# Two-layer modulated block: attention, pooling, convolution, gated feed-forward with split-precision matmuls

A Trainium2 kernel in raw Bass, and a series of changes to it. Each change is traced through the code, then its result is given.

SP streams weight slabs into the two slots of `raw`, ACT copies each slab into one of the four slots of `wh`, Pool writes the remainder `raw - wh` to `wl`, and PE multiplies with three products per block: high by high, high by low and low by high. The counts `w_loaded`, `rounded`, `split` and `used` order that chain, and a load from slab `RAW` on waits for the `split` of the slab two earlier. Around it, ACT squares `x`, Pool adds the squares in pairs, PE sums them, and DVE forms variances, modulation dots and normalised tiles. Most other dependencies between engines are named marks: `up` records a tally value at a producer and `seen` waits for it, with the values taken from a first build. Each of the two layers runs the projections, the attention, pooling and convolution branches, the output projection and a feed-forward in three groups.

## The inputs

The reference program's inputs, by name, type and shape:

~~~text
x: float32 [1, 512, 1024]
c: float32 [1, 1024]
ctx: float32 [1, 256, 1024]
c_ctx: float32 [1024]
w_ada: float32 [2, 1024, 6144]
b_ada: float32 [2, 6144]
g_pre1: float32 [2, 1024]
g_post1: float32 [2, 1024]
g_pre2: float32 [2, 1024]
g_post2: float32 [2, 1024]
w_in: float32 [2, 1024, 5376]
q_norm: float32 [2, 64]
k_norm: float32 [2, 64]
w_attn_o: float32 [2, 512, 1024]
pool_w: float32 [2, 4, 128, 128]
pool_scale: float32 [2, 512]
w_pool_o: float32 [2, 512, 1024]
conv_dw: float32 [2, 31, 512]
conv_b: float32 [2, 512]
conv_ln_g: float32 [2, 512]
conv_ln_b: float32 [2, 512]
w_conv_o: float32 [2, 512, 1024]
w_out: float32 [2, 1024, 1024]
w_ffn_in: float32 [2, 1024, 5632]
w_ffn_out: float32 [2, 2816, 1024]
~~~

## The kernel

This version passes the check below. Parts that the changes do not touch are left out, as marked.

~~~python
from contextlib import ExitStack, contextmanager
import numpy as np
import concourse.bass as bass
from concourse import mybir
F32 = mybir.dt.float32
F32R = mybir.dt.float32r
ACT = mybir.ActivationFunctionType
ALU = mybir.AluOpType
AX = mybir.AxisListType
P = 128
D = 1024
KT = D // P
CTX, LAT = 256, 512
T = CTX + LAT
LAYERS = 2
HD = 64
HEADS = 8
KV = 2
EPS = 1e-6
BR = 4
TAPS = 31
HALF = TAPS // 2
WIN = (2, 4, 8, 16)
D_FF = 2816
FT = D_FF // P
GROUPS = (8, 8, 6)
RING = 4
RAW = 2
ADA = 48
S_KV, S_Q, S_CONV, S_P0, S_POOL, S_P1, S_P2, S_OUT, S_FF = 0, 4, 8, 16, 32, 40, 56, 72, 80
FF_IN, FF_OUT = [], []
# ... lines 32 to 36 left out
SLABS = _s
POOL_ORDER = (("u", 3), ("u", 2), ("w", 3), ("u", 1), ("w", 2), ("u", 0), ("w", 1), ("w", 0))
ADA_PE, ADA_START = KT, 2 * KT
ADA_SLOTS = 6
ADA_STEPS = {}
for _ly, _phase, _first, _width, _steps in (
        (0, "p1", S_P1, 2, KT), (0, "out", S_OUT, 1, KT - 2), (0, "ffo0", FF_OUT[0], 1, KT),
        (0, "ffo1", FF_OUT[1], 1, KT), (1, "p1", SLABS + S_P1, 2, KT), (1, "out", SLABS + S_OUT, 1, 2)):
    for _j in range(_steps):
        ADA_STEPS[(_ly, _phase, _j)] = (ADA_START + 2 * len(ADA_STEPS), _first + _width * _j)
assert ADA_START + 2 * len(ADA_STEPS) == LAYERS * ADA
V_BADA, V_GPRE1, V_GPOST1, V_GPRE2, V_GPOST2 = 0, 48, 56, 64, 72
V_QN, V_KN, V_PS, V_DW = 80, 81, 82, 86
V_CB = V_DW + BR * TAPS
V_LG, V_LB = V_CB + BR, V_CB + 2 * BR
NV = V_LB + BR
C_ID, C_ONE, C_BLK, C_ROT, C_EDGE, C_COS, C_SIN = 0, 128, 256, 384, 512, 576, 576 + T
NC = C_SIN + T
TT = T // P
TOK = {"post1": 0, "post2": 0, "pre1": TT, "pre2": TT, "conv": 2 * TT, "k": 3 * TT, "q": 5 * TT}
NTOK = 5 * TT + TT * HEADS
GC, GL = HALF, HALF + CTX + HALF
GW = GL + LAT + HALF
CW = GW - 2 * HALF
UC, UL = 8, 8 + CTX + 8
UW = UL + LAT + 8
# ... lines 63 to 71 left out
def build(nc, io, known):
    noted, strides = {}, {}
    old_marks, old_strides = known
    class Tally:
        def __init__(self, name):
            self.name, self.sem, self.n = name, ctx.enter_context(nc.semaphore(name)), 0
            self.start, self.key, self.i = None, None, None
            tallies[name] = self
        def up(self, *name):
            self.n += 1
            if name:
                assert name not in noted, name
                noted[name] = (self.name, self.n, self.key)
            return self.sem, 1
        def ago(self, back=0):
            v = self.n - back
            if self.key is None:
                return self.sem, max(v, 1)
            return self.sem, self.i * old_strides.get((self.key, self.name), 0) + max(v, 1)
    tallies = {}
    def seen(*name, i=None, back=0):
        if name not in old_marks:
            assert not old_marks, name
            return tallies["rounded"].sem, 1
        tally, value, key = old_marks[name]
        if key is None or i is None:
            assert key is None or back == 0, name
            return tallies[tally].sem, value
        stride = old_strides[(key, tally)]
        return tallies[tally].sem, i * stride + (value - back * stride)
# ... lines 102 to 117 left out
    with ctx:
        def sb(name, shape, dt=F32):
            return ctx.enter_context(nc.sbuf_tensor(name, [P] + shape, dt))
        def overlay(name, size, *layouts):
            out = []
            for layout in layouts:
                with ExitStack() as open_:
                    for n, shape, dt in layout:
                        out.append(open_.enter_context(nc.sbuf_tensor(n, [P] + shape, dt)))
            sb(name, [size // 4])
            return out
# ... lines 129 to 159 left out
        const = sb("const", [NC])
        vec = sb("vec", [LAYERS, NV])
        cvec, silu_c = sb("cvec", [KT, 2]), sb("silu_c", [KT, 2])
        c_row = sb("c_row", [2, D])
        mod = sb("mod", [LAYERS, ADA, 2])
        gain = sb("gain", [LAYERS, 4, KT, 2])
        ust = sb("unit_stats", [4, 8])
        token_rs = sb("token_rs", [NTOK])
        ps = ctx.enter_context(nc.psum_tensor("ps", [P, 8, 512], F32))
        psf = ps[:].rearrange("p b n -> p (b n)")
        A = [psf[:, 0:1024], psf[:, 1024:2048]]
        B = psf[:, 2048:3072]
        O = psf[:, 3072:3584]
        DD = psf[:, 3584:4096]
        OD = psf[:, 3072:4096]
        def token_sum(kind, c, n):
            c += 2048 if kind in ("post1", "post2", "conv") else 3072
            return psf[:, c:c + n]
# ... lines 178 to 180 left out
        def sem(name):
            return ctx.enter_context(nc.semaphore(name))
# ... lines 183 to 185 left out
        const_loaded, c_row_loaded, x_stored, out_stored = (
            sem(n) for n in ("const_loaded", "c_row_loaded", "x_stored", "out_stored"))
        x_loaded = [sem(f"x_loaded{k}") for k in range(KT)]
        rounded, split, used = Tally("rounded"), sem("split"), sem("used")
        ada_sum = Tally("ada_sum")
# ... lines 191 to 200 left out
        def lo_of(ly):
            return 0 if ly == 0 else CTX
        def chunks(lo):
            return ([(0, CTX, 1)] if lo == 0 else []) + [(CTX, T, 0)]
        def at(w, c0, c1):
            return w[:, 256 + c0:256 + c1]
        def units(ly):
            out, b = [], 0
            for h in range(HEADS):
                for q0, nq, nk in ([(CTX, 4, T)] + ([(0, 2, CTX)] if ly == 0 else [])):
                    out += [(h, q0, nk, q, nq, b) for q in range(nq)]
                    b += 1
            return out
        def first_tile(n):
            return n // 2 + ADA_PE * (n % 2)
# ... lines 216 to 224 left out
        def q_scale(unit):
            h, q0, nk, q, nq, b = unit
            c = TOK["q"] + (q0 // P + q) * HEADS + h
            return token_rs[:, c:c + 1]
        pool_adds, pool_lows = (1, 4), (1, 3, 5)
        def square(k):
            return ns[:, (0, 1, 4, 5)[k % 4]]
        def norm_tile(n):
            return ns[:, (2, 3, 6)[n % 3]]
        block = ctx.enter_context(nc.Block())
        @block.sync
        def _(sp):
            eng_name[id(sp)] = "sp"
            total = LAYERS * SLABS
            def load(s, blocks, i=None):
                if s >= RAW or i is not None:
                    sp.wait_ge(split, s - RAW + 1 if i is None else i * RING + (s - RAW + 1))
                src = io["w"][s] if i is None else io["w"][bass.ds(i * RING + s, 1)].rearrange(
                    "a p n -> (a p) n")
                sp.dma_start(raw[:, s % RAW, 0:blocks * P], src[:, 0:blocks * P]).then_inc(
                    w_loaded[s % RAW], 16)
            def load_ada(k):
                if k >= ADA_START + 2:
                    sp.wait_ge(*seen("ada", k - 2))
                sp.dma_start(ada_raw[:, k % 2, :], io["ada"][k // ADA, k % ADA]).then_inc(ada_loaded[k % 2], 16)
            def load_run(a, b):
                s = a
                while s < b:
                    pat = [slab_blocks((s + k) % SLABS) for k in range(RING)]
                    n = 0
                    while s % RING == 0 and s + RING * (n + 1) <= b and pat == [
                            slab_blocks((s + RING * n + k) % SLABS) for k in range(RING)]:
                        n += 1
                    if n >= 2 and s >= RAW:
                        with sp.Fori(0, n) as i:
                            for k in range(RING):
                                load(s + k, pat[k], i)
                        s += RING * n
                    else:
                        load(s, pat[0])
                        s += 1
            sp.dma_start(c_row[:], io["c_row"]).then_inc(c_row_loaded, 16)
            load(0, KT)
            load(1, KT)
            for n in range(ADA_START):
                if n == ADA_START // 2:
                    load(2, 4)
                    load(3, 4)
                if n >= ADA_SLOTS:
                    sp.wait_ge(*seen("ada", first_tile(n - ADA_SLOTS)))
                sp.dma_start(ada_first[:, n % ADA_SLOTS, :], io["ada"][0, first_tile(n)]).then_inc(
                    ada_first_loaded[n % ADA_SLOTS], 16)
            at_s = RING
            for k, slab in ADA_STEPS.values():
                stop = min(slab + RING + 1, total)
                load_run(at_s, stop)
                at_s = stop
                load_ada(k)
                load_ada(k + 1)
            load_run(at_s, total)
        @block.gpsimd
        def _(pool):
            eng_name[id(pool)] = "pool"
            def split_slab(s, i=None):
                pool.wait_ge(rounded.sem, s + 1 if i is None else i * RING + (s + 1))
                nc.gpsimd.tensor_tensor(wl[:, s % RING, :], raw[:, s % RAW, :], wh[:, s % RING, :],
                                        ALU.subtract).then_inc(split, 1)
            def split_run(a, b):
                n = (b - a) // RING
                if n:
                    with pool.Fori(0, n) as i:
                        for k in range(RING):
                            split_slab(a + k, i)
                for s in range(a + RING * n, b):
                    split_slab(s)
            def add_squares(ly, st, lo, k):
                pool.wait_ge(*seen("sq", ly, st, k))
                pool.wait_ge(*seen("sq", ly, st, k - 1))
                nc.gpsimd.tensor_tensor(square(k - 1)[:, lo:T], square(k - 1)[:, lo:T], square(k)[:, lo:T],
                                        ALU.add).then_inc(*pool_norm.up("sq2", ly, st, k - 1))
            def residual(ly, st, lo, reload, nxt=None):
                for k in range(KT):
                    if k in pool_adds:
                        if reload:
                            pool.wait_ge(x_loaded[k], reload)
                        pool.wait_ge(*seen("rt", ly, st, k))
                        nc.gpsimd.tensor_tensor(x[:, k, lo:T], x[:, k, lo:T], norm_tile(k)[:, lo:T], ALU.add).then_inc(
                            *pool_norm.up("x", ly, st, k))
                    if k % 2 and nxt:
                        add_squares(*nxt, lo, k)
            def lows(ly, st, lo):
                for k in pool_lows:
                    pool.wait_ge(*seen("hh", ly, st, k))
                    nc.gpsimd.tensor_tensor(hl[:, k, lo:T], norm_tile(k)[:, lo:T], hh[:, k, lo:T],
                                            ALU.subtract).then_inc(*pool_norm.up("hl", ly, st, k))
            split_run(0, 2)
            for k in range(1, KT, 2):
                add_squares(0, "pre1", 0, k)
            split_run(2, RING)
            lows(0, "pre1", 0)
            at_s = RING
            for ly in range(LAYERS):
                lo = lo_of(ly)
                stop = ly * SLABS + S_FF + RING - 1
                split_run(at_s, stop)
                residual(ly, "post1", lo, 16 * (ly + 2), (ly, "pre2"))
                lows(ly, "pre2", lo)
                at_s = min((ly + 1) * SLABS + RING, LAYERS * SLABS)
                split_run(stop, at_s)
                residual(ly, "post2", lo, None, (1, "pre1") if ly == 0 else None)
                if ly == 0:
                    lows(1, "pre1", 0)
        @block.tensor
        def _(pe):
            eng_name[id(pe)] = "pe"
            last_use = {}
            def take(w, *name):
                if w in last_use:
                    pe.wait_ge(*seen("free", *last_use[w]))
                last_use[w] = name
            def gemm(out, slabs, xh, xl, cols, i=None, k_ready=None, start_k=0, n_k=None):
                kt = 0
                n_k = sum(nb for _, nb in slabs)
                for s, nb in slabs:
                    pe.wait_ge(split, s + 1 if i is None else i * RING + (s + 1))
                    for b in range(nb):
                        if k_ready is not None:
                            pe.wait_ge(*k_ready(kt))
                        for n, (w, m) in enumerate(((wh, xh), (wh, xl), (wl, xh))):
                            for c0, c1, _ in cols:
                                ins = nc.tensor.matmul(
                                    at(out, c0, c1), w[:, s % RING, b * P:(b + 1) * P], m[:, kt, c0:c1],
                                    start=(kt == 0 and n == 0), stop=(kt == n_k - 1 and n == 2))
                        kt += 1
                    ins.then_inc(used, 1)
            def gemm_pair(outs, slabs, k_ready, cols, i=None):
                n_k, kt = sum(nb for _, _, nb in slabs), 0
                for sa, sb, nb in slabs:
                    pe.wait_ge(split, sb + 1 if i is None else i * RING + (sb + 1))
                    for b in range(nb):
                        pe.wait_ge(*k_ready(kt))
                        for out, s in zip(outs, (sa, sb)):
                            for n, (w, m) in enumerate(((wh, hh), (wh, hl), (wl, hh))):
                                for c0, c1, _ in cols:
                                    ins = nc.tensor.matmul(
                                        at(out, c0, c1), w[:, s % RING, b * P:(b + 1) * P], m[:, kt, c0:c1],
                                        start=(kt == 0 and n == 0), stop=(kt == n_k - 1 and n == 2))
                            if b == nb - 1:
                                ins.then_inc(used, 1)
                        kt += 1
# ... lines 375 to 382 left out
            def sums(mat, src, cols, need, *name, w="B"):
                take(w, *name)
                pe.wait_ge(*seen(*need))
                for c0, c1, _ in cols:
                    ins = nc.tensor.matmul(at(B if w == "B" else OD, c0, c1), mat, src(c0, c1), start=True, stop=True)
                ins.then_inc(*pe_done.up(*name))
            def token_sums(src, lo, kind, start=True, stop=True):
                for t in range(lo // P, TT):
                    first, last = t == lo // P, t == TT - 1
                    ins = nc.tensor.matmul(token_sum(kind, TOK[kind] + t, 1), src[:, t * P:(t + 1) * P], ones[:, 0:1],
                                           start=start and first, stop=stop and last)
                return ins
            def head_sums(src, lo, col, per_tile):
                for t in range(lo // P, TT):
                    c = col + t * per_tile
                    ins = nc.tensor.matmul(token_sum("q", c, 2), src[:, t * P:(t + 1) * P],
                                           blk[:, 0:P:HD], start=True, stop=True)
                return ins
# ... lines 401 to 411 left out
            def square_sum(ly, st, lo, k):
                pe.wait_ge(*seen("sq2", ly, st, k))
                ins = token_sums(square(k), lo, st, start=(k == 0), stop=(k == KT - 2))
                ins.then_inc(*pe_done.up("sqsum", ly, st, k))
                noted[("stat", ly, st)] = noted[("sqsum", ly, st, k)]
            def t_cols(t):
                return lambda c0, c1: t[:, c0:c1]
            pe.wait_ge(const_loaded, 16 * 3)
            pe.wait_ge(*seen("silu"))
            for k in range(0, KT, 2):
                shift_tile(k)
                shift_tile(k + 1)
                square_sum(0, "pre1", 0, k)
            pe.wait_ge(*seen("free", "ada", 0, 0))
            for ly in range(LAYERS):
                s0 = ly * SLABS
                lo = lo_of(ly)
                cols, full = chunks(lo), chunks(0)
                def pre_ready(k):
                    return seen("hl", ly, "pre1", k)
                if ly:
                    for k in range(0, KT, 2):
                        square_sum(ly, "pre1", 0, k)
                spread(0, "pre1", ly, "pre1")
                tiles = ["k", "v", "q0", "q1", "q2", "q3"]
                def finish(n):
# ... lines 438 to 490 left out
                def values(u, part, parts):
                    h, q0, nk, q, nq, b = us[u]
                    if b == 0 and part == 0:
                        take("OD", "pvs", ly)
                        del last_use["OD"]
                    if part == 0:
                        take("O", "pv", ly, b)
                        if b == 0:
                            pe.wait_ge(*seen("tile", ly, "v"))
                        pe.wait_ge(*seen("free", "pt", ly, u))
                    ph, pl = ((pt0h, pt0l), (pt1h, pt1l))[b % 2]
                    d0 = HD * (h // 4)
                    share = nk // P // parts
                    for k in range(part * share, (part + 1) * share):
                        for n, (v, p) in enumerate(((vh, ph), (vh, pl), (vl, ph))):
                            ins = nc.tensor.matmul(O[0:HD, 0:nq * P], v[:, k, d0:d0 + HD], p[:, k, 0:nq * P],
                                                   start=(k == 0 and n == 0), stop=(k == nk // P - 1 and n == 2))
                    if part == parts - 1:
                        ins.then_inc(*pe_done.up("pv", ly, b))
# ... lines 510 to 545 left out
                for n, (kind, g) in enumerate(POOL_ORDER):
# ... lines 547 to 550 left out
                    else:
                        take(1, "pout", ly, g)
                        gemm(A[1], [(s, 1)], dh[:].rearrange("p (a t) -> p a t", a=1),
                             dl[:].rearrange("p (a t) -> p a t", a=1), cols,
                             k_ready=lambda k: seen("dl", ly, g))
                for j in range(KT):
                    if j == 2:
                        sums(ones, lambda c0, c1: cacc[:, 0, c0:c1], cols, ("cysum", ly), "cmu", ly)
                    if j == 4:
                        pe.wait_ge(*seen("cqsum", ly))
# ... lines 561 to 563 left out
                    take(0, "gate", ly, 1, j)
                    branch(1, yph, ypl, j, ready=(lambda k: seen("ypl", ly, k)) if j == 0 else None)
                branch_loop(2, ych, ycl, seen("ycl", ly, BR - 1))
                pe.wait_ge(*seen("free", "gate", ly, 2, 1, i=KT // 2 - 1))
                pe.wait_ge(*seen("free", "value", ly, 2, 1, i=KT // 2 - 1))
                del last_use[0], last_use[1]
                for j in range(KT):
                    take(j % 2, "out", ly, j)
                    gemm(A[j % 2], [(s0 + S_OUT + j, 8)], mh, ml, cols,
                         k_ready=(lambda k: seen("ml", ly, k % 2, i=k // 2)) if j == 0 else None)
                pe.wait_ge(*seen("ysum", ly, "post1"))
                token_sums(t3, lo, "post1").then_inc(*pe_done.up("stat", ly, "post1"))
# ... lines 576 to 582 left out
                for g, nf in enumerate(GROUPS):
# ... lines 584 to 594 left out
                    if g == 0:
                        ff_in(0, lambda k: seen("hl", ly, "pre2", k))
                    with repeat(pe, nf // 2 - (g == 0), ly, "ffin", g) as i:
                        ff_in(i + 1 if g == 0 else i)
# ... lines 599 to 601 left out
                    for j in range(KT):
                        take(j % 2, "ffo", ly, g, j)
                        gemm(A[j % 2], [(s + j, nf)], midh, midl, cols,
                             k_ready=(lambda k: seen("midl", ly, g, k % 2, i=k // 2)) if j == 0 else None)
                    for k in range(2):
                        pe.wait_ge(*seen("free", *last_use.pop(k)))
# ... lines 608 to 611 left out
        def _(act):
            eng_name[id(act)] = "act"
            nxt = [0]
            total = LAYERS * SLABS
            def round_slab(s, i=None):
                nb = slab_blocks(s % SLABS) if s >= RING else 8
                if i is None:
                    act.wait_ge(w_loaded[s % RAW], 16 * (s // RAW + 1))
# ... lines 620 to 624 left out
                nc.scalar.activation(wh[:, s % RING, 0:nb * P], raw[:, s % RAW, 0:nb * P],
                                     ACT.Copy).then_inc(*rounded.up())
            def rounds(s):
                while nxt[0] <= min(s, total - 1):
                    round_slab(nxt[0])
                    nxt[0] += 1
            def result_of(s, i=None):
                if i is None:
                    rounds(s + RING - 1)
                else:
                    round_slab(s + RING - 1, i)
                act.wait_ge(used, s + 1 if i is None else i * RING + (s + 1))
            def sq_in(st, lo, x_ready, store=False):
                for k in range(KT):
                    act.wait_ge(*x_ready(k))
                    if store:
                        act.dma_start(io["xs"][:, k, :], x[:, k, :]).then_inc(x_stored, 16)
                    if k >= 4:
                        act.wait_ge(*seen("sqsum", *st, k // 2 * 2 - 4))
                    nc.scalar.activation(square(k)[:, lo:T], x[:, k, lo:T],
                                         ACT.Square).then_inc(*act_tmp.up("sq", *st, k))
            def root(kind, n, *name, scale=1.0):
                act.wait_ge(*seen("var", *name))
                buf = token_rs[:, TOK[kind]:TOK[kind] + n]
                nc.scalar.activation(buf, buf, ACT.Sqrt, scale=scale).then_inc(*act_tmp.up("rs", *name))
            def h_high(ly, st, lo, shift):
                for k in range(KT):
                    act.wait_ge(*seen("t", ly, st, k))
                    t = norm_tile(k)
                    for c0, c1, s in chunks(lo):
                        ins = nc.scalar.activation(t[:, c0:c1] if k in pool_lows else hh[:, k, c0:c1], t[:, c0:c1],
                                                   ACT.Identity, bias=mod[:, ly, shift + k, s:s + 1])
                        if k in pool_lows:
                            ins.then_inc(*act_tmp.up())
                    if k in pool_lows:
                        act.wait_ge(*act_tmp.ago())
                        ins = nc.scalar.activation(hh[:, k, lo:T], t[:, lo:T], ACT.Copy)
                    ins.then_inc(*act_hi.up("hh", ly, st, k))
            act.dma_start(cvec[:], io["c"]).then_inc(const_loaded, 16)
            act.dma_start(vec[:], io["vec"]).then_inc(const_loaded, 16)
            act.dma_start(const[:], io["const"]).then_inc(const_loaded, 16)
            for k in range(KT):
                act.dma_start(x[:, k, :], io["x"][:, k, :]).then_inc(x_loaded[k], 16)
            act.wait_ge(const_loaded, 16 * 3)
            nc.scalar.activation(silu_c[:], cvec[:], ACT.Tanh, scale=0.5).then_inc(*act_tmp.up("ctanh"))
            act.wait_ge(c_row_loaded, 16)
            for n in range(2):
                nc.scalar.activation(psf[:, 1024 * n:1024 * (n + 1)], c_row[:, n, :], ACT.Tanh, scale=0.5).then_inc(
                    *act_tmp.up("c_tanh", n))
            for ly in range(LAYERS):
                s0 = ly * SLABS
                lo = lo_of(ly)
                cols, full = chunks(lo), chunks(0)
                if ly == 0:
                    rounds(1)
                    sq_in((0, "pre1"), 0, lambda k: (x_loaded[k], 16))
                    rounds(RING - 1)
                root("pre1", TT, ly, "pre1")
                h_high(ly, "pre1", 0, 0)
                prev = None
                for n, name in enumerate(["k", "v", "q0", "q1", "q2", "q3"]):
                    w, l0 = A[n % 2], (0 if name in "kv" else lo)
                    result_of(s0 + (S_KV + 2, S_KV + 3, S_Q, S_Q + 1, S_Q + 2, S_Q + 3)[n])
                    if prev:
                        act.wait_ge(*seen("tile", ly, prev))
                    if name == "v":
                        nc.scalar.activation(t1[:, 0:T], at(w, 0, T), ACT.Copy).then_inc(
                            *act_out.up("free", "gemm", ly, name))
                        noted[("vcopy", ly)] = noted[("free", "gemm", ly, name)]
                        act.wait_ge(*seen("vt", ly))
                        nc.scalar.activation(vh[:].rearrange("p a b -> p (a b)"), at(B, 0, T),
                                             ACT.Copy).then_inc(*act_hi.up("vh", ly))
                    else:
                        nc.scalar.activation(t1[:, l0:T], at(w, l0, T), ACT.Square).then_inc(
                            *act_tmp.up("tsq", ly, name))
                        gcol = V_KN if name == "k" else V_QN
                        nc.scalar.activation(t2[:, l0:T], at(w, l0, T), ACT.Copy,
                                             scale=vec[:, ly, gcol:gcol + 1]).then_inc(
                            *act_out.up("free", "gemm", ly, name))
                        if name == "k":
                            root("k", 2 * TT, ly, "k")
                        act.wait_ge(*seen("roped", ly, name))
                        if name == "k":
                            for kv in range(KV):
                                for p in range(2):
                                    ins = nc.scalar.activation(kk[64 * p:64 * p + 64, 2 * kv, :],
                                                               t2[64 * kv:64 * kv + 64, 0:T], ACT.Copy)
                        else:
                            j = int(name[1])
                            for p in range(2):
                                ins = nc.scalar.activation(qs[64 * p:64 * p + 64, 2 * j + p, l0:T],
                                                           t2[64 * p:64 * p + 64, l0:T], ACT.Copy)
                        ins.then_inc(*act_hi.up("hi", ly, name))
                    prev = name
                root("q", HEADS * TT, ly, "q", scale=1.0 / HD)
                result_of(s0 + S_CONV)
                act.wait_ge(*seen("stat", ly, "q3"))
                nc.scalar.activation(t1[:, lo:T], at(A[0], lo, T), ACT.Tanh, scale=0.5).then_inc(
                    *act_out.up("free", "cgate", ly, 0))
                result_of(s0 + S_CONV + 1)
                us = units(ly)
                act.wait_ge(*seen("tile", ly, "q3"))
                if ly:
                    act.wait_ge(x_stored, 16 * KT)
                def o_out(b, h, q0, nq):
                    act.wait_ge(*seen("pv", ly, b))
                    p = 64 * (h % 2)
                    nc.scalar.activation(o_raw[p:p + 64, h // 2, q0:q0 + nq * P], O[0:HD, 0:nq * P],
                                         ACT.Copy).then_inc(*act_out.up("free", "pv", ly, b))
# ... lines 734 to 852 left out
                def y_out(j, w, scale, st):
                    if j >= 2:
                        act.wait_ge(*seen("yadd", ly, st, j - 2))
                    nc.scalar.activation((t1, t2)[j % 2][:, lo:T], at(w, lo, T), ACT.Square,
                                         scale=scale).then_inc(*act_tmp.up("ysq", ly, st, j))
                    nc.scalar.activation(acc[:, j, lo:T], at(w, lo, T), ACT.Copy, scale=scale).then_inc(
                        *act_out.up("free", "out", ly, j))
                for j in range(KT):
                    result_of(s0 + S_OUT + j)
                    if j == 0:
                        act.wait_ge(*seen("ml", ly, 1, i=KT // 2 - 1))
                    y_out(j, A[j % 2], 0.5, "post1")
                for k in range(KT):
                    act.dma_start(x[:, k, lo:T], (io["x"] if ly == 0 else io["xs"])[:, k, lo:T]).then_inc(
                        x_loaded[k], 16)
                root("post1", TT, ly, "post1")
                sq_in((ly, "pre2"), lo, lambda k: seen("x", ly, "post1", k))
                root("pre2", TT, ly, "pre2")
                h_high(ly, "pre2", lo, 3 * KT)
                for g, nf in enumerate(GROUPS):
                    s = s0 + FF_IN[g]
                    with repeat(act, nf // 2, ly, "ffin", g) as i:
                        for c in range(2):
                            f = bass.ds(i * 2 + c, 1)
                            result_of(s + 2 * c, i)
                            act.wait_ge(*seen("free", "ffa", ly, g, 1 - c, i=i, back=1 - c))
                            nc.scalar.activation(t1[:, lo:T], at(A[0], lo, T), ACT.Tanh, scale=0.5).then_inc(
                                *act_tmp.up("fth", ly, g, c))
                            round_slab(s + 2 * c + 1 + RING - 1, i)
                            act.wait_ge(*seen("free", "ffb", ly, g, c, i=i))
                            nc.scalar.activation(midh[:, f, lo:T].rearrange("p a t -> p (a t)"), t3[:, lo:T],
                                                 ACT.Copy).then_inc(*act_hi.up("midh", ly, g, c))
                    nxt[0] += RING * (nf // 2)
                    for j in range(KT):
                        result_of(s0 + FF_OUT[g] + j)
                        if g == 0:
                            nc.scalar.activation(acc[:, j, lo:T], at(A[j % 2], lo, T), ACT.Copy).then_inc(
                                *act_out.up("free", "ffo", ly, g, j))
                        elif g == 2:
                            act.wait_ge(*seen("free", "ffo", ly, g, j))
                            if j >= 2:
                                act.wait_ge(*seen("yadd", ly, "post2", j - 2))
                            nc.scalar.activation((t1, t2)[j % 2][:, lo:T], acc[:, j, lo:T], ACT.Square).then_inc(
                                *act_tmp.up("ysq", ly, "post2", j))
                rounds(s0 + SLABS + RING - 1)
                root("post2", TT, ly, "post2")
                if ly == 0:
                    sq_in((1, "pre1"), 0, lambda k: seen("x", 0, "post2", k), store=True)
                else:
                    for k in range(KT):
                        act.wait_ge(*seen("x", ly, "post2", k))
                        act.dma_start(io["out"][:, k, :], x[:, k, CTX:T]).then_inc(out_stored, 16)
                    act.wait_ge(out_stored, 16 * KT)
        @block.vector
        def _(dve):
            eng_name[id(dve)] = "dve"
            v = nc.vector
            def link(ins, tally, *name):
                ins.then_inc(*tally.up(*name))
                dve.wait_ge(*tally.ago())
            def variance(kind, first, cols, n, *name):
                dve.wait_ge(*seen("stat", *name))
                c = TOK[kind] + first
                buf = token_rs[:, c:c + cols]
                link(v.tensor_scalar(buf, token_sum(kind, c, cols), 1.0 / n, EPS, ALU.mult, ALU.add), dve_tmp)
                link(v.reciprocal(buf, buf), dve_tmp, "var", *name)
            def normalise(ly, st, lo, which, shift):
                dve.wait_ge(*seen("spread", ly, st))
                def low(k):
                    dve.wait_ge(*seen("hh", ly, st, k))
                    for c0, c1, s in chunks(lo):
                        ins = v.scalar_tensor_tensor(out=hl[:, k, c0:c1], in0=norm_tile(k)[:, c0:c1],
                                                     scalar=mod[:, ly, shift + k, s:s + 1], in1=hh[:, k, c0:c1],
                                                     op0=ALU.add, op1=ALU.subtract)
                        ins.then_inc(*(dve_lo.up("hl", ly, st, k) if s == 0 else dve_lo.up()))
                for k in range(KT):
                    if k >= 3:
                        dve.wait_ge(*seen("hl", ly, st, k - 3))
                    for c0, c1, s in chunks(lo):
                        ins = v.scalar_tensor_tensor(
                            out=norm_tile(k)[:, c0:c1], in0=x[:, k, c0:c1],
                            scalar=gain[:, ly, which, k, s:s + 1], in1=at(B, c0, c1),
                            op0=ALU.mult, op1=ALU.mult)
                        ins.then_inc(*(dve_tmp.up("t", ly, st, k) if s == 0 else dve_tmp.up()))
                    if k and k - 1 not in pool_lows:
                        low(k - 1)
                noted[("free", "spread", ly, st)] = noted[("t", ly, st, KT - 1)]
                low(KT - 1)
            def residual(ly, st, lo, which, reload):
                dve.wait_ge(*seen("spread", ly, st))
                for k in range(KT):
                    if k >= 3:
                        dve.wait_ge(*seen("x", ly, st, k - 3))
                    for c0, c1, s in chunks(lo):
                        ins = v.scalar_tensor_tensor(
                            out=norm_tile(k)[:, c0:c1], in0=acc[:, k, c0:c1],
                            scalar=gain[:, ly, which, k, s:s + 1], in1=at(B, c0, c1),
                            op0=ALU.mult, op1=ALU.mult)
                        ins.then_inc(*(dve_tmp.up("rt", ly, st, k) if s == 0 else dve_tmp.up()))
                    if k not in pool_adds:
                        dve.wait_ge(*dve_tmp.ago())
                        if reload:
                            dve.wait_ge(x_loaded[k], reload)
                        v.tensor_tensor(x[:, k, lo:T], x[:, k, lo:T], norm_tile(k)[:, lo:T], ALU.add).then_inc(
                            *dve_tmp.up("x", ly, st, k))
                noted[("free", "spread", ly, st)] = noted[("rt", ly, st, KT - 1)]
# ... lines 959 to 981 left out
            def ada_dots(k, tile, scratch):
                for s in range(2):
                    link(v.tensor_tensor_reduce(out=scratch, in0=tile, in1=c_row[:, s, :], scale=1.0, scalar=0.0,
                                                op0=ALU.mult, op1=ALU.add,
                                                accum_out=mod[:, k // ADA, k % ADA, s:s + 1]),
                         ada_dot, *(("ada", k) if s else ()))
            def ada_step(*step):
                if step not in ADA_STEPS:
                    return
                for k in (ADA_STEPS[step][0], ADA_STEPS[step][0] + 1):
                    dve.wait_ge(ada_loaded[k % 2], 16 * ((k - ADA_START) // 2 + 1))
                    ada_dots(k, ada_raw[:, k % 2, :], OD)
                    if k % KT == KT - 1:
                        modulation(k // ADA, k % ADA // KT)
# ... lines 996 to 1002 left out
            for n in range(2):
# ... lines 1004 to 1006 left out
                link(v.tensor_scalar(c_row[:, n, :], c_row[:, n, :], 0.5, None, ALU.mult), dve_tmp)
            for k in range(ADA_PE, ADA_START):
                n = 2 * (k - ADA_PE) + 1
                dve.wait_ge(ada_first_loaded[n % ADA_SLOTS], 16 * (n // ADA_SLOTS + 1))
                ada_dots(k, ada_first[:, n % ADA_SLOTS, :], psf[:, 0:1024])
            variance("pre1", 0, TT, D, 0, "pre1")
            modulation(0, 1)
            modulation(0, 0)
            for ly in range(LAYERS):
                s0 = ly * SLABS
                lo = lo_of(ly)
                cols, full = chunks(lo), chunks(0)
                normalise(ly, "pre1", 0, 0, 0)
                for n, name in enumerate(["k", "v", "q0", "q1", "q2", "q3"]):
                    l0 = 0 if name in "kv" else lo
# ... lines 1022 to 1096 left out
                def tap(j, t, shift):
                    w = vec[:, ly, bass.ds(V_DW + j * TAPS + t, 1)]
                    src = cg[:, j, bass.ds(shift + a0, CW - a0)]
                    return v.scalar_tensor_tensor(out=cacc[:, j, a0:CW], in0=src, scalar=w,
                                                  in1=cacc[:, j, a0:CW], op0=ALU.mult, op1=ALU.add)
                FIRST = TAPS - 5 * (KT // 2)
# ... lines 1103 to 1194 left out
                def ln_sum():
                    dve.wait_ge(*seen("cy", ly, BR - 1))
                    link(v.tensor_tensor(ca[0], cy[0], cy[1], ALU.add), dve_tmp)
                    link(v.tensor_tensor(ca[0], ca[0], cy[2], ALU.add), dve_tmp)
                    link(v.tensor_tensor(ca[0], ca[0], cy[3], ALU.add), dve_tmp, "cysum", ly)
                def ln_centre():
                    dve.wait_ge(*seen("cmu", ly))
                    link(v.tensor_scalar(ca[1], at(B, lo, T), 1.0 / (BR * P), None, ALU.mult), dve_out,
                         "free", "cmu", ly)
                    for j in range(BR):
                        v.tensor_tensor(cy[j], cy[j], ca[1], ALU.subtract).then_inc(*dve_tmp.up("cc", ly, j))
# ... lines 1206 to 1212 left out
                def ln_scale():
                    dve.wait_ge(*seen("spread", ly, "conv"))
                    for j in range(BR):
                        v.tensor_tensor(cy[j], cy[j], at(B, lo, T), ALU.mult).then_inc(*dve_tmp.up("cn", ly, j))
                    noted[("free", "spread", ly, "conv")] = noted[("cn", ly, BR - 1)]
# ... lines 1218 to 1286 left out
                if ly == 0:
                    variance("pre1", 0, TT, D, 1, "pre1")
    return noted, strides
def program(nc, scratch, io):
    known = build(scratch[0], scratch[1], ({}, {}))
    build(nc, io, known)
# ... lines 1293 to 1296 left out
    def put(s, w, cols, k0=0, k1=KT):
        n = k1 - k0
        out[s, :, 0:n * P] = w[k0 * P:k1 * P, cols:cols + P].reshape(n, P, P).transpose(1, 0, 2).reshape(P, n * P)
# ... lines 1300 to 1325 left out
def constants():
# ... lines 1327 to 1336 left out
    for g, w in enumerate(WIN):
        for t in range(8):
            c[:, C_EDGE + 16 * g + t] = w / min(w, t + w // 2)
            c[:, C_EDGE + 16 * g + 8 + t] = w / min(w, (8 - t) + w // 2)
    n_freq = HD // 4
    inv = (1.0 / (np.float32(10000.0) ** (np.arange(n_freq, dtype=np.float32) / np.float32(n_freq)))).astype(np.float32)
# ... lines 1343 to 1351 left out
def kernel(**inputs):
# ... lines 1353 to 1355 left out
    def fm(v):
        return v.T.reshape(-1, P, v.shape[0]).transpose(1, 0, 2)
    def fv(v):
        return v.reshape(-1, P).T
    w = np.zeros((LAYERS * SLABS, P, KT * P), np.float32)
    vec = np.zeros((P, LAYERS, NV), np.float32)
    ada = np.empty((LAYERS, ADA, P, KT * P), np.float32)
    for l in range(LAYERS):
        slabs_of(l, *(a[k][l] for k in ("w_in", "w_attn_o", "pool_w", "w_pool_o", "w_conv_o", "w_out",
                                        "w_ffn_in", "w_ffn_out")), w[l * SLABS:(l + 1) * SLABS])
        ada[l] = a["w_ada"][l].T.reshape(ADA, P, D)
        vec[:, l, V_BADA:V_BADA + ADA] = fv(a["b_ada"][l])
# ... lines 1368 to 1382 left out
    def core():
        nc = Bacc("TRN2", target_bir_lowering=False, num_devices=1, dynamic_dma_scratch_size=1024)
        io = {k: nc.dram_tensor(f"in_{k}", v.shape, F32, kind="ExternalInput").ap() for k, v in arrays.items()}
        io["xs"] = nc.dram_tensor("x_between", (P, KT, T), F32).ap()
        io["out"] = nc.dram_tensor("out", (P, KT, LAT), F32, kind="ExternalOutput").ap()
        return nc, io
# ... lines 1389 to 1394 left out
~~~

## The check

Each version is built for the chip and then run in the instruction-level simulator with its race detector on. The run must end, and the outputs must be finite and agree with the reference within bounds. A version can fail by a data race (a PSUM bank conflict among them), a semaphore race, a deadlock, NaN or inf, wrong values, a read of memory that it has not written, or a refusal by the build. The simulator fills memory that was never written with NaN and refuses most reads of bytes that still belong to an earlier tile.

## Change 1, to the kernel above

~~~diff
--- before.py
+++ after.py
@@ -264,17 +264,12 @@
                         load(s, pat[0])
                         s += 1
             sp.dma_start(c_row[:], io["c_row"]).then_inc(c_row_loaded, 16)
-            load(0, KT)
-            load(1, KT)
             for n in range(ADA_START):
-                if n == ADA_START // 2:
-                    load(2, 4)
-                    load(3, 4)
                 if n >= ADA_SLOTS:
                     sp.wait_ge(*seen("ada", first_tile(n - ADA_SLOTS)))
                 sp.dma_start(ada_first[:, n % ADA_SLOTS, :], io["ada"][0, first_tile(n)]).then_inc(
                     ada_first_loaded[n % ADA_SLOTS], 16)
-            at_s = RING
+            at_s = 0
             for k, slab in ADA_STEPS.values():
                 stop = min(slab + RING + 1, total)
                 load_run(at_s, stop)
@@ -317,19 +312,18 @@
                     pool.wait_ge(*seen("hh", ly, st, k))
                     nc.gpsimd.tensor_tensor(hl[:, k, lo:T], norm_tile(k)[:, lo:T], hh[:, k, lo:T],
                                             ALU.subtract).then_inc(*pool_norm.up("hl", ly, st, k))
-            split_run(0, 2)
             for k in range(1, KT, 2):
                 add_squares(0, "pre1", 0, k)
-            split_run(2, RING)
+            at_s = 2
+            split_run(0, at_s)
             lows(0, "pre1", 0)
-            at_s = RING
             for ly in range(LAYERS):
                 lo = lo_of(ly)
                 stop = ly * SLABS + S_FF + RING - 1
                 split_run(at_s, stop)
                 residual(ly, "post1", lo, 16 * (ly + 2), (ly, "pre2"))
                 lows(ly, "pre2", lo)
-                at_s = min((ly + 1) * SLABS + RING, LAYERS * SLABS)
+                at_s = min((ly + 1) * SLABS + RING - 1, LAYERS * SLABS)
                 split_run(stop, at_s)
                 residual(ly, "post2", lo, None, (1, "pre1") if ly == 0 else None)
                 if ly == 0:
@@ -894,7 +888,6 @@
                                 act.wait_ge(*seen("yadd", ly, "post2", j - 2))
                             nc.scalar.activation((t1, t2)[j % 2][:, lo:T], acc[:, j, lo:T], ACT.Square).then_inc(
                                 *act_tmp.up("ysq", ly, "post2", j))
-                rounds(s0 + SLABS + RING - 1)
                 root("post2", TT, ly, "post2")
                 if ly == 0:
                     sq_in((1, "pre1"), 0, lambda k: seen("x", 0, "post2", k), store=True)
~~~

The first four slab loads move behind the `ada_first` loads, Pool splits slabs 0 and 1 after `add_squares` and the rest later, and the layer-boundary rounding and splitting shrink. Two things are to be checked: whether the `ada_first` loop can finish while ACT waits on `w_loaded` in `rounds(1)` ahead of `sq_in`, and whether every slab Pool splits before the "post2" `residual` is already counted in `rounded`.

SP's loop sends tiles in the order of `first_tile(n)`: even `n` carries tiles 0 to 7 for PE's `shift_tile`, odd `n` tiles 8 to 15 for DVE's `ada_dots`. From n = 6 each load waits for the tile six loads back, so n = 10 needs tile 2. On PE, `shift_tile(2)` stands behind `square_sum(0, "pre1", 0, 0)`, which waits for "sq2" 0 from Pool's `add_squares`.

Pool waits there for "sq" 0 and 1, which ACT writes in `sq_in`, behind `rounds(1)`. `round_slab(0)` waits for `w_loaded[0]` to reach 16. It stands at 0, because slab 0 is now loaded by `load_run(at_s, stop)`, after the loop. SP waits for PE, PE for Pool, Pool for ACT and ACT for SP. DVE starves too: its tile 13 is load n = 11, queued behind n = 10.

At the layer boundary, Pool's last slab is `(ly + 1) * SLABS + 2`, and ACT's final `result_of` rounds through that same slab. That place agrees, but no engine gets there.

Verdict: it deadlocks.

Result: the version deadlocked.

~~~text
DeadlockException: Deadlock detected!
simulate(): machine quiescent with 50 timeline(s) still parked — deadlock:
  core 0 I-1168: parked on DeviceAcquire { device: Engine { engine: PE, component: WAIT_STAGE }, role: OTHER, parts: DeviceParts { mask: 65535, mode: 0 } }
  core 0 I-1168: parked on SemWait { wait: SyncWait { sync_type: semaphore, id: 134, ant_name: Some("pool_norm"), wait_mode: sem_ge_imm, wait_value: Some(1), wait_reg: None }, receive_overhead_ns: 29 }
  core 0 I-1169: parked on DeviceAcquire { device: Engine { engine: PE, component: WAIT_STAGE }, role: OTHER, parts: DeviceParts { mask: 65535, mode: 0 } }
  core 0 I-1170: parked on DeviceAcquire { device: Engine { engine: PE, component: WAIT_STAGE }, role: OTHER, parts: DeviceParts { mask: 65535, mode: 0 } }
[cut]
~~~

## Change 2, to the kernel above

~~~diff
--- before.py
+++ after.py
@@ -317,12 +317,11 @@
                     pool.wait_ge(*seen("hh", ly, st, k))
                     nc.gpsimd.tensor_tensor(hl[:, k, lo:T], norm_tile(k)[:, lo:T], hh[:, k, lo:T],
                                             ALU.subtract).then_inc(*pool_norm.up("hl", ly, st, k))
-            split_run(0, 2)
             for k in range(1, KT, 2):
                 add_squares(0, "pre1", 0, k)
-            split_run(2, RING)
+            at_s = 2
+            split_run(0, at_s)
             lows(0, "pre1", 0)
-            at_s = RING
             for ly in range(LAYERS):
                 lo = lo_of(ly)
                 stop = ly * SLABS + S_FF + RING - 1
~~~

Pool now runs the first `add_squares` before any split, then splits slabs 0 and 1, and leaves slabs 2 and 3 until after the first `lows`. Two things are to be checked: whether `add_squares` can finish while SP holds at `load(2, 4)` for `split`, and whether ACT's `rounds(RING - 1)` before `h_high` needs only splits that Pool makes ahead of `lows`.

SP issues `load(0, KT)`, `load(1, KT)` and tile loads n = 0 to 7 before `load(2, 4)`, which waits for `split` to reach 1. Those eight loads carry tiles 0 to 3 and 8 to 11; their own waits, at n = 6 and 7, are for tiles 0 and 8. ACT's `rounds(1)` needs only slabs 0 and 1. In `sq_in`, k = 4 and 5 wait for "sqsum" 0, and k = 6 and 7 for "sqsum" 2. PE reaches `square_sum` for k = 2 after `shift_tile(3)`, and tile 3 is load n = 6. All eight squares are therefore written while SP holds, and the four `add_squares` finish. Pool then splits slabs 0 and 1, and SP goes on.

`rounds(RING - 1)` rounds slabs 2 and 3, which need `w_loaded[0]` and `w_loaded[1]` at 32. Their loads wait for `split` at 1 and 2, the counts from `split_run(0, at_s)`, ahead of `lows`. Splits 3 and 4 follow `lows`. They gate SP's loads of slabs 4 and 5, and no rounding before `h_high` asks for those slabs.

Verdict: it passes the check.

Result: the version passed the check.

## Change 3, on top of change 2

~~~diff
--- before.py
+++ after.py
@@ -264,17 +264,12 @@
                         load(s, pat[0])
                         s += 1
             sp.dma_start(c_row[:], io["c_row"]).then_inc(c_row_loaded, 16)
-            load(0, KT)
-            load(1, KT)
             for n in range(ADA_START):
-                if n == ADA_START // 2:
-                    load(2, 4)
-                    load(3, 4)
                 if n >= ADA_SLOTS:
                     sp.wait_ge(*seen("ada", first_tile(n - ADA_SLOTS)))
                 sp.dma_start(ada_first[:, n % ADA_SLOTS, :], io["ada"][0, first_tile(n)]).then_inc(
                     ada_first_loaded[n % ADA_SLOTS], 16)
-            at_s = RING
+            at_s = 0
             for k, slab in ADA_STEPS.values():
                 stop = min(slab + RING + 1, total)
                 load_run(at_s, stop)
@@ -675,11 +670,11 @@
                 lo = lo_of(ly)
                 cols, full = chunks(lo), chunks(0)
                 if ly == 0:
+                    sq_in((0, "pre1"), 0, lambda k: (x_loaded[k], 16))
                     rounds(1)
-                    sq_in((0, "pre1"), 0, lambda k: (x_loaded[k], 16))
-                    rounds(RING - 1)
                 root("pre1", TT, ly, "pre1")
                 h_high(ly, "pre1", 0, 0)
+                rounds(s0 + RING - 1)
                 prev = None
                 for n, name in enumerate(["k", "v", "q0", "q1", "q2", "q3"]):
                     w, l0 = A[n % 2], (0 if name in "kv" else lo)
@@ -893,7 +888,6 @@
                                 act.wait_ge(*seen("yadd", ly, "post2", j - 2))
                             nc.scalar.activation((t1, t2)[j % 2][:, lo:T], acc[:, j, lo:T], ACT.Square).then_inc(
                                 *act_tmp.up("ysq", ly, "post2", j))
-                rounds(s0 + SLABS + RING - 1)
                 root("post2", TT, ly, "post2")
                 if ly == 0:
                     sq_in((1, "pre1"), 0, lambda k: seen("x", 0, "post2", k), store=True)
~~~

The first slab loads move behind the `ada_first` loads, ACT rounds slabs 0 and 1 after `sq_in` and each layer's remaining opening slabs after `h_high`, and the layer-end `rounds` goes. Two things are to be checked: whether SP's `ada_first` loop finishes without any `split`, and whether each `rounded` count Pool awaits before the "post2" `residual` is reached without that residual's `x`.

SP's loop now waits only on "ada" marks. ACT reaches `sq_in` before any `rounds`, and Pool reaches `add_squares` before any `split_run`, so PE's `square_sum` calls between the `shift_tile` calls get their "sq2" values without a slab. DVE's dots read tile loads and `c_row`, and no slab. The loop ends, and `load_run` then loads slabs 0 and 1 with no wait on `split`.

At the end of layer 0, Pool runs `split_run(stop, at_s)` with `at_s` equal to `SLABS + RING`. Its last slab is `SLABS + 3`, so it waits for `rounded` at `SLABS + 4`. ACT's last `result_of` is for slab `SLABS - 1` and calls `rounds` for `SLABS + 2`, which leaves `rounded` at `SLABS + 3`.

The missing round is in `rounds(s0 + RING - 1)` of layer 1, behind `sq_in((1, "pre1"), ...)`. That waits at k = 1 for "x" of "post2". `pool_adds` is (1, 4), so Pool writes that `x` in `residual`, after the stuck `split_run`. Pool waits for ACT and ACT for Pool; DVE's residual stops too, at k = 4, on the same `x`.

Verdict: it deadlocks.

Result: the version deadlocked.

~~~text
DeadlockException: Deadlock detected!
simulate(): machine quiescent with 54 timeline(s) still parked — deadlock:
  core 0 I-1044: parked on SemWait { wait: SyncWait { sync_type: semaphore, id: 122, ant_name: Some("rounded"), wait_mode: sem_ge_imm, wait_value: Some(152), wait_reg: None }, receive_overhead_ns: 35 }
  core 0 I-1046: parked on DeviceAcquire { device: Engine { engine: Pool, component: WAIT_STAGE }, role: OTHER, parts: DeviceParts { mask: 65535, mode: 0 } }
  core 0 I-1048: parked on DeviceAcquire { device: Engine { engine: Pool, component: WAIT_STAGE }, role: OTHER, parts: DeviceParts { mask: 65535, mode: 0 } }
  core 0 I-10958: parked on SemWait { wait: SyncWait { sync_type: semaphore, id: 134, ant_name: Some("pool_norm"), wait_mode: sem_ge_imm, wait_value: Some(17), wait_reg: None }, receive_overhead_ns: 4 }
[cut]
~~~

## Change 4, on top of change 2

~~~diff
--- before.py
+++ after.py
@@ -274,7 +274,7 @@
                     sp.wait_ge(*seen("ada", first_tile(n - ADA_SLOTS)))
                 sp.dma_start(ada_first[:, n % ADA_SLOTS, :], io["ada"][0, first_tile(n)]).then_inc(
                     ada_first_loaded[n % ADA_SLOTS], 16)
-            at_s = RING
+            at_s = 0
             for k, slab in ADA_STEPS.values():
                 stop = min(slab + RING + 1, total)
                 load_run(at_s, stop)
@@ -328,7 +328,7 @@
                 split_run(at_s, stop)
                 residual(ly, "post1", lo, 16 * (ly + 2), (ly, "pre2"))
                 lows(ly, "pre2", lo)
-                at_s = min((ly + 1) * SLABS + RING, LAYERS * SLABS)
+                at_s = min((ly + 1) * SLABS + RING - 1, LAYERS * SLABS)
                 split_run(stop, at_s)
                 residual(ly, "post2", lo, None, (1, "pre1") if ly == 0 else None)
                 if ly == 0:
@@ -675,11 +675,11 @@
                 lo = lo_of(ly)
                 cols, full = chunks(lo), chunks(0)
                 if ly == 0:
+                    sq_in((0, "pre1"), 0, lambda k: (x_loaded[k], 16))
                     rounds(1)
-                    sq_in((0, "pre1"), 0, lambda k: (x_loaded[k], 16))
-                    rounds(RING - 1)
                 root("pre1", TT, ly, "pre1")
                 h_high(ly, "pre1", 0, 0)
+                rounds(s0 + RING - 1)
                 prev = None
                 for n, name in enumerate(["k", "v", "q0", "q1", "q2", "q3"]):
                     w, l0 = A[n % 2], (0 if name in "kv" else lo)
@@ -893,7 +893,6 @@
                                 act.wait_ge(*seen("yadd", ly, "post2", j - 2))
                             nc.scalar.activation((t1, t2)[j % 2][:, lo:T], acc[:, j, lo:T], ACT.Square).then_inc(
                                 *act_tmp.up("ysq", ly, "post2", j))
-                rounds(s0 + SLABS + RING - 1)
                 root("post2", TT, ly, "post2")
                 if ly == 0:
                     sq_in((1, "pre1"), 0, lambda k: seen("x", 0, "post2", k), store=True)
~~~

SP's `load_run` now starts at slab 0 after the opening loads, ACT's opening rounds move behind `sq_in` and `h_high`, and the layer-boundary rounding and splitting end one slab earlier. Two things are to be checked: whether ACT's split point and Pool's `at_s` agree at the layer boundary, and whether each slab enters `raw` once, with `w_loaded` counts matching the waits in `round_slab`.

At the layer boundary Pool splits through slab `(ly + 1) * SLABS + 2`. ACT's last `result_of` is for slab `s0 + SLABS - 1` and rounds three further, through the same slab. The next slab is rounded after `h_high` and split after `lows`, so the two sides agree.

SP still issues `load(0, KT)`, `load(1, KT)`, `load(2, 4)` and `load(3, 4)`, and `load_run` now starts at 0 and issues all four again. In `load`, slab 0 waits for nothing, and slab 2 waits for `split` at 1. That count was already met for the opening `load(2, 4)`. The second load of slab 0 and the second load of slab 2 therefore go out with only slab 1 between them, both writing `raw` slot 0, and no wait between them covers the first one's `w_loaded[0]`. The Trainium skill's page "DMA: Bandwidth & Descriptors" says that a later write on one queue may finish before an earlier one, so the two writes race.

The counts are wrong too: `round_slab(4)` waits for 48 on `w_loaded[0]`, which the repeated slab 0 supplies. The write race comes first, at the third load of `load_run`.

Verdict: it fails with a data race.

Result: the version failed with a data race.

~~~text
RaceCondition: Single-core race (core 0)
WRITE(w_raw) without proper synchronization with prior op WRITE(w_raw) that updates w_loaded0 to 48, but this WRITE only waited on w_loaded0 >= 32. Both are SDMA packets (numbered per (queue, engine) ring, over the whole run, in the order their producers registered them): prior is packets on HWDGE queue of SP (qSPDynamicHW) engines 0,1,2,3,4,5,6,7,8,9,10,11,12,13,14,15 (#21 on engine 0); current is packets on HWDGE queue of SP (qSPDynamicHW) engines 0,1,2,3,4,5,6,7,8,9,10,11,12,13,14,15 (#23 on engine 0): same ring (engine 0), but no packet from #21 up to (not including) #23 carries DMB or WB, [cut]
[cut]
~~~

## Change 5, to the kernel above

~~~diff
--- before.py
+++ after.py
@@ -264,8 +264,8 @@
                         load(s, pat[0])
                         s += 1
             sp.dma_start(c_row[:], io["c_row"]).then_inc(c_row_loaded, 16)
-            load(0, KT)
-            load(1, KT)
+            load(0, 4)
+            load(1, 4)
             for n in range(ADA_START):
                 if n == ADA_START // 2:
                     load(2, 4)
~~~

The opening loads of slabs 0 and 1 now bring in four blocks each instead of `KT`. Two things are to be checked: whether every block of `raw` that `round_slab` and `split_slab` read for the first `RING` slabs has been written by then, and whether the matmuls on slabs 0 and 1 take only their first four blocks from `wh` and `wl`.

`load(s, blocks)` writes `raw[:, s % RAW, 0:blocks * P]`, so with 4 blocks it fills columns 0 to 511 of a 1024-column slot. The first four slabs now all arrive that way: 0 and 2 in slot 0, 1 and 3 in slot 1. The reader is ACT: `round_slab` sets `nb = slab_blocks(s % SLABS) if s >= RING else 8`, so for slabs 0 to 3 it reads `raw[:, s % RAW, 0:nb * P]` over 8 blocks, columns 0 to 1023. Pool's `split_slab` reads the whole slot as well.

ACT reaches `rounds(1)` ahead of `sq_in`. `round_slab(0)` waits for `w_loaded[0]` at 16, which `load(0, 4)` alone supplies. The activation then reads columns 512 to 1023 of slot 0, which no load has written.

The matmuls read `wh` and `wl`, after a wait on `split` that follows the rounding and the subtraction. How many blocks they take cannot matter: the check refuses this `ACT.Copy` read of memory that was never written, and ACT makes that read before the first slab reaches PE.

Verdict: it reads memory that it has not written, or goes out of bounds.

Result: the version read memory that it had not written, or went out of bounds.

~~~text
RuntimeError: Attempt to read data for sbuf tensor w_raw (id: 42) accessed memory that's partially uninitialized
~~~
